# A change to a kernel

A Trainium2 kernel in Tile. Each change is traced through the code before it is run; then its result is given, and at the end why.

## The inputs

From the reference program:

~~~python
D_MODEL = 1024
BATCH = 1
SEQ = 1024
DEPTH = 1
DEC_BATCH = 8
DEC_SEQ = 16
PAST_LEN = 128
CHUNK = 64
LEFT_CHUNKS = 8
ATTN_REACH = LEFT_CHUNKS * CHUNK
N_HEADS_A = 8
HEAD_DIM_A = 64
D_A = N_HEADS_A * HEAD_DIM_A
REL_CLIP = 128
N_REL = 2 * REL_CLIP + 1
MLP_CHUNK = 128
N_GROUPS_B = 4
D_B = 512
GROUP_DIM_B = D_B // N_GROUPS_B
D_FF = ((8 * D_MODEL // 3 + 255) // 256) * 256
CONV_W = 3
N_BRANCH = 2
D_IN = 3 * D_A + 2 * D_B + N_BRANCH * D_MODEL
EPS = 1e-6
kernel_name = 'streaming_band_attn_spatial_gating_convffn'
_first_inputs = setup_inputs
_narrow_inputs = setup_inputs
~~~

The reference program's inputs, by name, type and shape:

~~~text
x_prompt: float32 [1, 1024, 1024]
x_sample: float32 [8, 16, 1024]
cache_attn_k: float32 [1, 8, 128, 8, 64]
cache_attn_v: float32 [1, 8, 128, 8, 64]
cache_ffn_conv: float32 [1, 8, 2, 2816]
c_prompt: float32 [1, 1024]
c_sample: float32 [8, 1024]
norm1_g: float32 [1, 1024]
norm2_g: float32 [1, 1024]
w_ada: float32 [1, 1024, 6144]
b_ada: float32 [1, 6144]
w_in: float32 [1, 1024, 4608]
q_norm_g: float32 [1, 64]
k_norm_g: float32 [1, 64]
rel_bias: float32 [1, 8, 257]
v_norm_g: float32 [1, 512]
w_spatial: float32 [1, 4, 128, 128]
b_spatial: float32 [1, 4, 128]
w_out_a: float32 [1, 512, 1024]
w_out_b: float32 [1, 512, 1024]
w_out: float32 [1, 1024, 1024]
w_ffn_in: float32 [1, 1024, 5632]
ffn_conv_w: float32 [1, 3, 2816]
ffn_conv_b: float32 [1, 2816]
w_ffn_out: float32 [1, 2816, 1024]
~~~

## The kernel

This version passes the check below. Parts that the changes do not touch are left out, as marked.

~~~python
from contextlib import ExitStack
from itertools import zip_longest
import concourse.bass as bass
import concourse.tile as tile
from concourse import mybir
from concourse._compat import with_exitstack
from concourse.masks import make_identity
F32 = mybir.dt.float32
F32R = mybir.dt.float32r
AF = mybir.ActivationFunctionType
ALU = mybir.AluOpType
AX = mybir.AxisListType
P = 128
D = 1024
KD = D // P
SEQ = 1024
NTP = SEQ // P
NT = NTP + 1
TOK = NT * P
CH = 384
NC = TOK // CH
QB = TOK // 4
DB, DS = 8, 16
H, DH = 8, 64
DA = H * DH
NPAIR = H // 2
NREL = 257
BAND = 640
DFF = 2816
NF = DFF // P
EPS = 1e-6
NEG = -1.0e30
@with_exitstack
def tile_layer(ctx: ExitStack, tc: tile.TileContext, io):
    nc = tc.nc
    pe, act, dve, pool, sp = nc.tensor, nc.scalar, nc.vector, nc.gpsimd, nc.sync
    ctx_h = ExitStack()
    const = ctx.enter_context(tc.tile_pool(name="const", bufs=1))
    xp = ctx.enter_context(tc.tile_pool(name="xp", bufs=1))
    wp = ctx.enter_context(tc.tile_pool(name="wp", bufs=9))
    wst = ctx.enter_context(tc.tile_pool(name="wst", bufs=5))
    slot = ctx.enter_context(tc.tile_pool(name="slot", bufs=14))
    psums = ctx.enter_context(ExitStack())
    banks = {}
    def psum_phase(mm, tp, s):
        psums.close()
        pl = psums.enter_context(tc.tile_pool(name=f"psum{mm}{tp}{s}", bufs=1, space=bass.MemoryType.PSUM))
        banks.update(pool=pl, mm=mm, tp=tp, s=s)
    psum_phase(3, 3, 1)
    dram = ctx.enter_context(tc.tile_pool(name="dram", bufs=1, space=bass.MemoryType.DRAM))
    def dap(t, off, ap):
        return bass.AP(tensor=t.tensor, offset=t.offset + off, ap=ap)
    def stile(n, name, dt=F32):
        t = slot.tile([P, 1152], dt, tag="s", name=name)
        return t[:, :n]
    def mmps(name, n=512):
        return banks["pool"].tile([P, 512], F32, tag="mm", name=name, bufs=banks["mm"])[:, :n]
    def tpps(name, n=512):
        return banks["pool"].tile([P, 512], F32, tag="tp", name=name, bufs=banks["tp"])[:, :n]
    def sps2(name):
        return banks["pool"].tile([P, 2, 512], F32, tag="s", name=name, bufs=banks["s"])
    def split(hi, lo, src, eng=None):
        act.activation(hi, src, AF.Copy)
        (eng or dve).tensor_tensor(lo, src, hi.bitcast(F32), ALU.subtract)
    def load_w(src, shape, name, eng=None):
        n = 1
        for s in shape:
            n *= s
        st = wst.tile([P, 512], F32, tag="wst", name=f"{name}s")
        dst = st[:, :n]
        if len(shape) == 2:
            dst = dst.rearrange("p (a b) -> p a b", a=shape[0])
        if len(shape) == 3:
            dst = dst.rearrange("p (c a b) -> p c a b", c=shape[0], a=shape[1])
            for i in range(shape[0]):
                sp.dma_start(dst[:, i], src[:, i])
        else:
            sp.dma_start(dst, src)
        w = wp.tile([P, 2, 512], F32R, tag="w", name=name)
        split(w[:, 0, :n], w[:, 1, :n], st[:, :n], eng)
        return w
    def mm3(ps, pairs):
        n = len(pairs)
        for i, (ah, al, bh, bl) in enumerate(pairs):
            pe.matmul(ps, lhsT=ah, rhs=bh, start=(i == 0), stop=False)
            pe.matmul(ps, lhsT=ah, rhs=bl, start=False, stop=False)
            pe.matmul(ps, lhsT=al, rhs=bh, start=False, stop=(i == n - 1))
    def mm_tok(ps, xT, w, t, n):
        c, o = divmod(t * P, CH)
        hi, lo = xT[0][c], xT[1][c]
        mm3(ps, [(hi[:, k, o:o + P], lo[:, k, o:o + P], w[k][:, 0, :n], w[k][:, 1, :n]) for k in range(len(w))])
    def mm_feat(ps, xT, w, o, c):
        hi, lo = xT[0][c], xT[1][c]
        mm3(ps, [(w[k][:, 0, o:o + P], w[k][:, 1, o:o + P], hi[:, k, :], lo[:, k, :]) for k in range(len(w))])
    def new_xT(name):
        return [[xp.tile([P, KD, CH], F32R, tag=f"x{a}{c}", name=f"{name}{a}{c}") for c in range(NC)] for a in range(2)]
    ident = const.tile([P, P], F32, name="ident")
    make_identity(nc, ident)
    mhalf = const.tile([P, 4], F32, name="mhalf")
    pool.memset(mhalf, -0.5)
    def rstd_of(ss, n, width, pl, name):
        r = pl.tile([P, n], F32, tag=f"rs{n}", name=name, bufs=3)
        pool.tensor_scalar(r, ss, 1.0 / width, EPS, ALU.mult, ALU.add)
        pool.tensor_tensor(r, r, mhalf[:, 0:n], ALU.pow)
        return r
    NPAR = 2 * KD + KD + KD + 4 * NF + 1
    parT = const.tile([P, P], F32, name="parT")
    G2 = const.tile([P, KD, 9], F32, name="G2")
    S2 = const.tile([P, KD, 9], F32, name="S2")
    ada_d = dram.tile([3, P, 512], F32, name="ada_d")
    mb_d = dram.tile([KD, P, TOK], F32, name="mb_d")
    ga_d = dram.tile([KD, P, TOK], F32, name="ga_d")
    x1_d = dram.tile([TOK, D], F32, name="x1_d")
    aT_d = [dram.tile([P, TOK], F32, name=f"aT_d{f}") for f in range(NF)]
    rel_d = dram.tile([H, 512], F32, name="rel_d")
    relx_d = dram.tile([H, P, 512], F32, name="relx_d")
    x_p = io["x_prompt"].rearrange("b s d -> (b s) d")
    x_s = io["x_sample"].rearrange("b s d -> (b s) d")
    def xrows(t):
        return x_p[t * P:(t + 1) * P, :] if t < NTP else x_s
    w_in = io["w_in"][0]
    w_ada = io["w_ada"][0]
    cond = ctx_h.enter_context(tc.tile_pool(name="cond", bufs=1))
    cT = cond.tile([P, KD, 32], F32, name="cT")
    bp = ctx_h.enter_context(tc.tile_pool(name="bp", bufs=1))
    G1 = bp.tile([P, KD, 9], F32, name="G1")
    S1 = bp.tile([P, KD, 9], F32, name="S1")
    craw = stile(D, "craw")
    parr = cond.tile([P, P], F32, name="parr")
# ... lines 130 to 132 left out
    def load_x(c):
        buf = xp.tile([P, 3, D], F32, tag=f"x{c}2", name=f"xin{c}") if c < 2 else None
        for t in range(3 * c, 3 * c + 3):
            xts[t] = stile(D, f"x{t}") if buf is None else buf[:, t - 3 * c, :]
            sp.dma_start(xts[t], xrows(t))
            little()
            yield
    small = []
    def little():
        if small:
            sp.dma_start(*small.pop(0))
    def feat_rows(t):
        return t.rearrange("o (f p) -> (o f) p", p=P)
# ... lines 146 to 148 left out
    for src, n in rowsrc:
# ... lines 150 to 153 left out
    def load_ada(q):
        for u in (0, 2, 1, 3):
            dst = stile(D, f"adaw0_{q}_{u}").rearrange("p (k n) -> p k n", k=4)
            c0 = (u // 2) * D + q * 256
            r0 = (u % 2) * 512
            sp.dma_start(dst, w_ada[r0:r0 + 512, c0:c0 + 256].rearrange("(k r) n -> r k n", k=4))
            little()
            ada_u[q, u] = dst
            yield
    def both(*gens):
        for _ in zip_longest(*gens):
            pass
    both(load_ada(0), load_x(0))
    def load_block(src, n0, n, name, nk=KD, eng=None):
        return [load_w(src[k * P:(k + 1) * P, n0:n0 + n], [n], f"{name}_{k}", eng) for k in range(nk)]
    def load_pairs(src, n0, name, nk=KD):
        w = []
        for k in range(0, nk, 2):
            t = load_w(src[k * P:(k + 2) * P, n0:n0 + 256].rearrange("(k r) n -> r k n", k=2), [2, 256], f"{name}_{k}")
            w += [t[:, :, 0:256], t[:, :, 256:512]]
        return w
# ... lines 175 to 177 left out
    ps = tpps("cps")
# ... lines 179 to 181 left out
    def normalise(xt, pl, jk, nm):
        ss = pl.tile([P, 1], F32, tag="ss", name=f"{nm}ss", bufs=4)
        act.activation(jk, xt, AF.Square, accum_out=ss)
        r = rstd_of(ss, 1, D, pl, f"{nm}r")
        dve.tensor_scalar(xt, xt, r, None, ALU.mult)
    def transpose_k(c, k, xs, nm):
        ps = tpps(f"{nm}ps{c}_{k}", CH)
        for i in range(3):
            pe.transpose(ps[:, i * P:(i + 1) * P], xs[i][:, k * P:(k + 1) * P], ident)
        return ps
    def modulate(xT, c, k, x, G, S, pl, nm, tag="modt", bufs=3):
        npr = CH if c < NC - 1 else CH - P
        t = pl.tile([P, CH], F32, tag=tag, name=f"{nm}t{c}_{k}", bufs=bufs)
        hi, lo = xT[0][c][:, k, :], xT[1][c][:, k, :]
# ... lines 196 to 221 left out
    def ada_T(sb, g):
        pst = tpps(f"adat{g}")
        for b in range(4):
            pe.transpose(pst[:, b * P:(b + 1) * P], sb[:, b * P:(b + 1) * P], ident)
        return pst.rearrange("p (b j r) -> p j b r", b=4, j=4)
    def bc9(v):
        return v.unsqueeze(2).to_broadcast([P, KD, 9])
    h1T = new_xT("h1T")
    wv = []
    NE = 5
    vbps = [mmps(f"vbps{t}") for t in range(3)]
    jps = sps2("jps").rearrange("p a b -> p (a b)")
    def mm_tok_k(ps, xT, w, t, k, n):
        c, o = divmod(t * P, CH)
        ah, al = xT[0][c][:, k, o:o + P], xT[1][c][:, k, o:o + P]
        pe.matmul(ps, lhsT=ah, rhs=w[:, 0, :n], start=(k == 0), stop=False)
        pe.matmul(ps, lhsT=ah, rhs=w[:, 1, :n], start=False, stop=False)
        pe.matmul(ps, lhsT=al, rhs=w[:, 0, :n], start=False, stop=(k == KD - 1))
    def vb_early(q, c):
        for k in (2 * q, 2 * q + 1):
            for t in range(3 * c, min(3 * c + 3, NE)):
                mm_tok_k(vbps[t], h1T, wv[k], t, k, 512)
    def load_wv(q):
        for k in (2 * q, 2 * q + 1):
            wv.append(load_w(w_in[k * P:(k + 1) * P, 2048:2560], [512], f"wv_{k}", pool))
    def ada_mm(q):
        ps = tpps(f"adaps0_{q}", P)
        for k in range(KD):
            for j in range(4):
                pe.matmul(ps[32 * j:32 * j + 32, :], lhsT=cT[:, k, :], rhs=ada_u[q, 2 * (j // 2) + k // 4][:, k % 4, (j % 2) * P:(j % 2 + 1) * P], start=(k == 0), stop=(k == KD - 1))
        return ps
    def shift_scale(q, ps):
        sb = bp.tile([P, P], F32, tag="adasb", name=f"adasb0_{q}", bufs=2)
        dve.tensor_copy(sb, ps)
        pst = tpps(f"adat0_{q}", P)
        pe.transpose(pst, sb, ident)
        pv = pst.rearrange("p (j r) -> p j r", j=4)
        qs = slice(2 * q, 2 * q + 2)
        def per_feature(v):
            return v[:, qs].unsqueeze(2).to_broadcast([P, 2, 9])
        dve.tensor_tensor(G1[:, qs, :], pv[:, 2:4, 0:9], per_feature(adab[:, KD:]), ALU.add)
        dve.tensor_tensor(G1[:, qs, :], G1[:, qs, :], per_feature(n1g), ALU.mult)
        dve.tensor_tensor(S1[:, qs, :], pv[:, 0:2, 0:9], per_feature(adab[:, 0:KD]), ALU.add)
    def modulate_q(c, q):
        for k in (2 * q, 2 * q + 1):
            modulate(h1T, c, k, xk[c][k], G1, S1, bp, "h1")
    xk = []
    ps0 = ada_mm(0)
    ps = tpps("parps")
# ... lines 271 to 278 left out
    qgc = const.tile([P, 1], F32, name="qgc")
# ... lines 280 to 334 left out
    if True:
        vg = bp.tile([P, 512], F32, name="vg")
        sp.dma_start(vg, dap(io["v_norm_g"], 0, [[0, P], [1, 512]]))
        bsp = bp.tile([P, 4, P], F32, name="bsp")
# ... lines 339 to 341 left out
        wsT = bp.tile([P, 4, P], F32, name="wsT")
        ps = tpps("wsps")
# ... lines 344 to 347 left out
        wss = bp.tile([P, 4, P], F32, name="wss")
# ... lines 349 to 352 left out
        def mix_tile(t, vn):
            ws = wsT if t < NTP else wss
            mp = tpps(f"mixps{t}")
            for g in range(4):
                pe.matmul(mp[:, g * P:(g + 1) * P], lhsT=vn[:, g * P:(g + 1) * P], rhs=ws[:, g, :], start=True, stop=True)
            for g in range(4):
                md, ms, bs = mix[g][:, t * P:(t + 1) * P], mp[:, g * P:(g + 1) * P], bsp[:, g, :]
                if t == NTP:
                    md, ms = md.rearrange("p (b s) -> p b s", b=DB), ms.rearrange("p (b s) -> p b s", b=DB)
                    bs = bsp[:, g, 0:DS].unsqueeze(1).to_broadcast([P, DB, DS])
                dve.tensor_tensor(md, ms, bs, ALU.add)
# ... lines 364 to 371 left out
        for t in range(NT):
# ... lines 373 to 377 left out
            gv = bp.tile([P, 512], F32, tag="gv", name=f"gv{t}", bufs=2)
            act.activation(gv, ps, AF.Gelu_apprx_tanh)
            vn = bp.tile([P, 512], F32, tag="vn", name=f"vn{t}", bufs=2)
            ss = bp.tile([P, 1], F32, tag="ss", name=f"vss{t}", bufs=4)
# ... lines 382 to 391 left out
        for g in range(4):
# ... lines 393 to 395 left out
            for c in range(NC):
# ... lines 397 to 399 left out
                u = bp.tile([P, 512], F32, tag="gv", name=f"u{g}_{c}", bufs=2)[:, :CH]
# ... lines 401 to 435 left out
        for _ in ada_steps:
# ... lines 437 to 439 left out
    with tc.tile_pool(name="atp", bufs=1) as atp:
        kg = atp.tile([P, DH], F32, name="kg")
# ... lines 442 to 447 left out
        def out_rows(new, cached, t, c0, n):
            if t < NTP:
                return io[new].rearrange("o b s h d -> (o b s) (h d)")[(t - 4) * P:(t - 3) * P, c0:c0 + n]
            return io[cached].rearrange("o b s h d -> (o b s) (h d)")[:, c0:c0 + n]
# ... lines 452 to 469 left out
        def project_qk(p):
# ... lines 471 to 476 left out
            ks[p] = kk
            def finish(t, qk):
                tp = mmps(f"qkt{p}_{t}")
                pe.transpose(tp[:, 0:P], qk[:, 0:P], ident)
                pe.transpose(tp[:, P:2 * P], qk[:, P:2 * P], ident)
                kt = tp[:, P:2 * P]
                made.add((p, t))
                if t == NTP:
                    act.activation(sqT[:, p, :], tp[:, 0:P], AF.Copy, scale=qgc)
                    dve.tensor_copy(skT[:, p, :], kt)
                    return
                ts_ = slice(t * P, (t + 1) * P)
                for e in range(2):
                    hs, os_ = halves(e)
                    act.activation(kk[e][hs, ts_], kt[hs], AF.Copy)
                    dve.tensor_tensor(kk[e][os_, ts_], kt[hs], kk[e][hs, ts_].bitcast(F32), ALU.subtract)
                assert p == 0 or (p - 1, t) in asked
                act.activation(qf[:, ts_], tp[:, 0:P], AF.Copy, scale=qgc)
            pend = []
            for t in range(NT):
                ps = mmps(f"qkps{p}_{t}", 2 * P)
                mm_tok(ps, h1T, w, t, 2 * P)
                qk = atp.tile([P, 2 * P], F32, tag="qk", name=f"qk{p}_{t}", bufs=3)
                act.activation(qk, ps, AF.Square)
                ss = atp.tile([P, 4], F32, tag="ss4", name=f"ss{p}_{t}", bufs=3)
# ... lines 502 to 515 left out
        def softmax_rows(s, ssum, m):
            dve.tensor_scalar(m, m, -1.0, None, ALU.mult)
            act.activation(s, s, AF.Exp, bias=m, accum_out=ssum)
            dve.reciprocal(ssum, ssum)
            dve.tensor_scalar(s, s, ssum, None, ALU.mult)
        def load_bias(p):
            bias = []
            for e in range(2):
                h = 2 * p + e
                b = atp.tile([P, BAND], F32, tag="bias", name=f"bias{h}", bufs=2)
                for i in range(2):
                    sp.dma_start(b[:, 192 * i:192 * (i + 1)], dap(rel_d, h * 512, [[0, P], [1, 192]]))
                sp.dma_start(b[:, 384:640], dap(relx_d, h * P * 512 + 254, [[511, P], [1, 256]]))
                pool.memset(b[0:64, 576:640], NEG)
                pool.memset(b[64:128, 0:64], NEG)
                bias.append(b)
            return bias
        def halves(e):
            return slice(64 * e, 64 * e + 64), slice(64 - 64 * e, 128 - 64 * e)
        qls = [atp.tile([P, 2, P], F32R, name=f"ql{i}") for i in range(2)]
        for ql in qls:
            pool.memset(ql.bitcast(F32), 0.0)
        def queries(p, t):
            qd = atp.tile([P, 2, P], F32R, tag="qd", name=f"qd{p}_{t}", bufs=2)
            ql = qls[t % 2]
            q = qf[:, t * P:(t + 1) * P]
            asked.add((p, t))
            act.activation(qd, q.unsqueeze(1).to_broadcast([P, 2, P]), AF.Copy)
            for e in range(2):
                hs, os_ = halves(e)
                pool.tensor_tensor(ql[hs, e, :], q[hs], qd[hs, e, :].bitcast(F32), ALU.subtract)
                dve.tensor_copy(qd[os_, e, :], q[hs])
            return qd, ql
        def attend(p, t, e, out):
# ... lines 550 to 556 left out
            L = min(BAND, (t + 1) * P)
# ... lines 558 to 568 left out
            s = atp.tile([P, BAND], F32, tag="sc", name=f"sc{p}_{t}_{e}", bufs=2)
            st = atp.tile([P, 4], F32, tag="st", name=f"st{p}_{t}_{e}", bufs=5)
# ... lines 571 to 573 left out
            pT = atp.tile([P, BAND], F32, tag="pT", name=f"pT{p}_{t}_{e}", bufs=3)
# ... lines 575 to 590 left out
        def sample_setup():
            qs = stile(DB * NPAIR * 32 + P, "qbd")
            bc, bn = qs[:, DB * NPAIR * 32:], atp.tile([P, DS], F32, name="bn")
# ... lines 594 to 603 left out
        def sample(b):
# ... lines 605 to 621 left out
            s = atp.tile([P, BAND], F32, tag="sc", name=f"ssc{b}", bufs=2)
            st = atp.tile([P, 4], F32, tag="st", name=f"sst{b}", bufs=5)
# ... lines 624 to 632 left out
            pT = atp.tile([P, BAND], F32, tag="pT", name=f"spT{b}", bufs=3)
# ... lines 634 to 640 left out
            ob = atp.tile([P, P], F32, tag="qk", name=f"sob{b}", bufs=3)
# ... lines 642 to 649 left out
        def gate_a(blk):
            wg = load_pairs(w_in, 2560 + 256 * blk, f"wga{blk}")
            for i in range(2):
                for c in range(NC):
                    ps = mmps(f"gaps{blk}_{i}_{c}", CH)
                    mm_feat(ps, h1T, wg, i * P, c)
                    g = wst.tile([P, 512], F32, tag="wst", name=f"ga{blk}_{i}_{c}")[:, :CH]
                    act.activation(g, ps, AF.Copy)
                    sp.dma_start(ga_d[2 * blk + i, :, c * CH:(c + 1) * CH], g)
                    yield
        for _ in project_v(0):
# ... lines 661 to 666 left out
        for _ in range(NT):
# ... lines 668 to 670 left out
        def rest(p):
            return [(qks[p], 0.3)] * 2
        def qk(p, n=NT):
            return [(qks[p], 2.7)] * n
        def gate(n):
            return [(gates, 3.9)] * n
# ... lines 677 to 681 left out
        live = []
        def step():
            for g in list(live):
                if next(g, live) is live:
                    live.remove(g)
# ... lines 687 to 706 left out
        while live:
            step()
    def gate_rows(g, j, gp, gs):
        base = (g * P + 32 * j) * 512
        sp.dma_start(gp, dap(ada_d, base, [[0, P], [1, 512]]))
        for b in range(DB):
            sp.dma_start(gs[DS * b:DS * (b + 1), :], dap(ada_d, base + (1 + b) * 512, [[0, DS], [1, 512]]))
# ... lines 714 to 716 left out
        hi, lo = stile(TOK, f"oah{p}", F32R), stile(TOK, f"oal{p}", F32R)
# ... lines 718 to 728 left out
    with tc.tile_pool(name="mp", bufs=1) as mp_:
        for j in range(KD):
# ... lines 731 to 737 left out
            for c in range(NC):
# ... lines 739 to 741 left out
                m = mp_.tile([P, CH], F32, tag="m", name=f"m{j}_{c}", bufs=3)
# ... lines 743 to 745 left out
    NV = 306
    def staged(name, n=512):
        return wst.tile([P, 512], F32, tag="wst", name=name)[:, :n]
    class Operands:
        def __init__(self, u):
            self.u, self.g, self.r = u, {}, {}
        def raws(self, names):
            for n in names:
                self.r[n] = stile(4 * QB, f"raw{n}{self.u}").rearrange("p (k n) -> p k n", k=4)
        def slots(self, names):
            for n in names:
                self.g[n] = [stile(4 * QB, f"op{n}{self.u}", F32R).rearrange("p (k n) -> p k n", k=4)]
        def chunks(self, c, names):
            ts = [xp.tile([P, 10, QB], F32R, tag=f"x{a}{c}", name=f"op{self.u}{a}{c}") for a in range(2)]
            for i, n in enumerate(names[:4]):
                self.g[n] = [ts[i // 2][:, 4 * (i % 2):4 * (i % 2) + 4, :]]
            self.g[names[4]] = [t[:, 8:10, :] for t in ts]
        def at(self, op, k):
            r = []
            for part in "hl":
                g = self.g[op + part]
                r.append(g[0][:, k, :] if len(g) == 1 else g[k // 2][:, k % 2, :])
            return r
        def sum(self, dst, x, y, op, a=0, b=QB):
            dve.tensor_tensor(*(self.r[n][:, :, a:b] for n in (dst, x, y)), op)
        def split(self, op, src):
            h, l, r = self.g[op + "h"], self.g[op + "l"], [self.r[src]]
            n = max(len(h), len(l))
            for i in range(n):
                hh, ll, rr = (g[i] if len(g) == n else g[0][:, 2 * i:2 * i + 2, :] for g in (h, l, r))
                act.activation(hh, rr, AF.Copy)
                dve.tensor_tensor(ll, rr, hh.bitcast(F32), ALU.subtract)
        def modulated(self, name, k, x, o, on_act=True):
            t = self.r[name][:, k % 4, o:o + x.shape[-1]]
            if on_act:
                act.activation(t, x, AF.Identity, bias=S2[:, k, 0:1], scale=G2[:, k, 0:1])
            else:
                dve.tensor_scalar(t, x, G2[:, k, 0:1], S2[:, k, 0:1], ALU.mult, ALU.add)
        def modulated_samples(self, name, h, x, o):
            t = self.r[name][:, :, o:o + P].rearrange("p k (b s) -> p k b s", b=DB)
            ks = slice(4 * h, 4 * h + 4)
            for v, src, op in ((G2, x.rearrange("p (k b s) -> p k b s", k=4, b=DB), ALU.mult), (S2, t, ALU.add)):
                dve.tensor_tensor(t, src, v[:, ks, 1:9].unsqueeze(3).to_broadcast([P, 4, DB, DS]), op)
    def x1_T(ts, k, nm):
        ps = tpps(f"h2ps{nm}_{k}", P * len(ts))
        for i, t in enumerate(ts):
            pe.transpose(ps[:, i * P:(i + 1) * P], x1[t][:, k * P:(k + 1) * P], ident)
        return ps
    opnd = [Operands(0), Operands(1)]
    RAWS = ["11", "12", "21", "22"]
    SUMS = {"S1": ("S1", "21", "22", ALU.add), "S3": ("21", "11", "21", ALU.subtract), "S2": ("11", "S1", "11", ALU.subtract), "S4": ("12", "12", "11", ALU.subtract)}
    HOME = {"A11": "11", "A12": "12", "A22": "22", "S1": "S1", "S3": "21", "S2": "11", "S4": "12"}
    def sums(o, names, a=0, b=QB):
        for n in names:
            o.sum(*SUMS[n], a, b)
    def low_slot(o, n):
        o.slots([n + "l"])
        o.split(n, HOME[n])
    ORDER = [NTP] + list(range(NTP))
    def transposed(t, h):
        ps = tpps(f"h2psT{t}_{h}")
        for i in range(4):
            pe.transpose(ps[:, i * P:(i + 1) * P], x1[t][:, (4 * h + i) * P:(4 * h + i + 1) * P], ident)
        return ps
# ... lines 810 to 885 left out
    nrm = ctx.enter_context(tc.tile_pool(name="nrm", bufs=1))
    glast = nrm.tile([P, 512], F32, name="glast")
    ccT = nrm.tile([P, 3, P], F32, name="ccT")
# ... lines 889 to 894 left out
    ps = tpps("ccps")
# ... lines 896 to 901 left out
    ow = g1pool.enter_context(tc.tile_pool(name="ow", bufs=1))
    g1p, g1s = (ow.tile([P, D], F32, name=n) for n in ("g1p", "g1s"))
    junk2 = ow.tile([P, D], mybir.dt.bfloat16, name="junk2")
# ... lines 905 to 910 left out
    def up_weights(f, W):
# ... lines 912 to 917 left out
        b11, b12, b21, b22 = raw[0, 0], raw[0, 1], raw[1, 0], raw[1, 1]
        def put(name, src):
            w = wp.tile([P, 2, 512], F32R, tag="w", name=f"w{name}_{f}")
            split(w[:, 0, :], w[:, 1, :], src)
            W[name] = w
# ... lines 923 to 930 left out
        t2 = staged(f"t2_{f}")
# ... lines 932 to 948 left out
    W = [{} for _ in range(NF)]
    ws = [up_weights(f, W[f]) for f in range(NF)]
    by_hand = ctx.enter_context(ExitStack())
    by_hand.enter_context(tc.manual_schedule(engines={pe.engine, act.engine, dve.engine}))
    passes = [(0, ORDER[:5]), (1, ORDER), (0, ORDER[5:])]
    def wo_tiles(blk, i, wo):
        for k in range(KD):
            wo.append(load_w(w_o[k * P:(k + 1) * P, 512 * blk:512 * (blk + 1)], [512], f"wo{i}_{k}"))
            yield
# ... lines 958 to 963 left out
    def spend(a, d):
        credit["act"] -= a
        credit["dve"] -= d
    def fill_in(e):
        while e is not None and min(credit.values()) > 0:
            t, scaled, a, d = e
            if not ((scaled_at.get(t, 1 << 20) <= step_n) if scaled else halves_done[t] == 2):
                break
            spend(a, d)
            e = next(fill, None)
        return e
    def scale_tile(t, ss):
        r = rstd_of(ss, 1, D, nrm, f"x1n{t}r")
        later.append((step_n + 3, lambda: dve.tensor_scalar(x1[t], x1[t], r, None, ALU.mult)))
        scaled_at[t] = step_n + 5
    def square_tile(t):
        ss = nrm.tile([P, 1], F32, tag="ss", name=f"x1n{t}ss", bufs=4)
        act.activation(junk2, x1[t], AF.Square, accum_out=ss)
        later.append((step_n + 1, lambda: scale_tile(t, ss)))
    def do_later():
        for e in [e for e in later if e[0] <= step_n]:
            later.remove(e)
            e[1]()
# ... lines 987 to 989 left out
    for _ in loads[0]:
        pass
    for i, (blk, tiles) in enumerate(passes):
        for t in tiles:
            bs = slice(512 * blk, 512 * (blk + 1))
            xr = ow.tile([P, 512], F32, tag="xr", name=f"xr{blk}_{t}", bufs=4)
# ... lines 996 to 999 left out
            for k in range(KD):
# ... lines 1001 to 1006 left out
                last = t == tiles[-1]
                if (last and (i < 2 or k in (1, 3, 5))) or (t == tiles[-2] and k == KD - 1):
                    if next(loads[i + 1], loads) is not loads:
                        spend(0.63, 0.69)
                do_later()
                if i != 1 or not last:
                    item = fill_in(item)
                if i == 2 and last:
                    for _ in fill:
                        pass
                    if k >= 3:
                        next(pair1)
            gt = g1p if t < NTP else g1s
            dve.tensor_tensor(x1[t][:, bs], ps, gt[:, bs], ALU.mult)
            (pool if i == 0 else dve).tensor_tensor(x1[t][:, bs], x1[t][:, bs], xr, ALU.add)
            spend(0.0, 0.7 if i == 0 else 1.4)
            halves_done[t] += 1
            if (i, t) == (2, 5):
                item = next(fill)
            if halves_done[t] == 2:
                spend(1.25, 0.75)
                sp.dma_start(x1_d[t * P:(t + 1) * P, :], x1[t])
                later.append((step_n + 2, lambda t=t: square_tile(t)))
    while len(later) != 1 or later[0][0] - step_n > 4 or len(scaled_at) < NT:
        step_n += 1
        do_later()
    g1pool.close()
    fp = ctx.enter_context(tc.tile_pool(name="fp", bufs=1))
    def vtile(name, n=QB):
        return fp.tile([P, NV], F32, tag="v", name=name, bufs=16)[:, :n]
    wfo = io["w_ffn_out"][0]
    glv = glast[:, 0:18 * NF].rearrange("p (r f) -> p f r", f=NF)
    def product(ps, u, op, w, begin):
        n = 0
        for k in range(4):
            hi, lo = opnd[u].at(op, k)
            ks = slice(k * P, (k + 1) * P)
            for wj, x in ((0, hi), (0, lo), (1, hi)):
                pe.matmul(ps, lhsT=w[:, wj, ks], rhs=x, start=(begin and n == 0), stop=(n == 11), skip_group_check=True)
                n += 1
    halo = [None]
    def gate_rows_in(f, c, fill):
# ... lines 1049 to 1051 left out
        else:
            pool.tensor_copy(gp[:, 0:2], halo[0])
        npr = QB - P if c == 0 else QB
        halo[0] = gp[:, npr:npr + 2]
        fill(gp[:, 2:2 + npr], QB - npr, QB)
        sg = None
        if c == 0:
# ... lines 1059 to 1065 left out
    def conv(f, c, gp, sg, npr):
        w0, w1, w2, bb = convw[:, 0, f:f + 1], convw[:, 1, f:f + 1], convw[:, 2, f:f + 1], convb[:, f:f + 1]
        gc = vtile(f"gc{f}_{c}")
        parts = [(gp[:, 0:npr], gp[:, 1:npr + 1], gp[:, 2:npr + 2], gc[:, QB - npr:])]
        if sg is not None:
            parts.append((sg[:, :, 0:16], sg[:, :, 1:17], sg[:, :, 2:18], gc[:, :P].rearrange("p (b s) -> p b s", b=DB)))
        for a0, a1, a2, g in parts:
            act.activation(g, a0, AF.Identity, bias=bb, scale=w0)
            dve.scalar_tensor_tensor(g, a1, w1, g, ALU.mult, ALU.add)
            dve.scalar_tensor_tensor(g, a2, w2, g, ALU.mult, ALU.add)
        act.activation(gc, gc, AF.Gelu_apprx_tanh)
        return gc
    def gated(f, c, gc, up):
        dve.tensor_tensor(gc, gc, up, ALU.mult)
        sp.dma_start(aT_d[f][:, c * QB:(c + 1) * QB], gc)
    def unit(f, u, W):
        ca, cb = 2 * u, 2 * u + 1
        X, Y, Z = (mmps(f"{n}{f}_{u}", QB) for n in "XYZ")
        product(X, u, "A11", W["B11"], True)
        x1c = vtile(f"x1c{f}_{u}")
        act.activation(x1c, X, AF.Copy)
        yield
        product(Y, u, "A12", W["B21"], True)
        def sum_in(dst, a, b):
            y, x = Y[:, a:b], x1c[:, a:b]
            if len(dst.shape) == 3:
                y, x = (v.rearrange("p (b s) -> p b s", b=DB) for v in (y, x))
            dve.tensor_tensor(dst, y, x, ALU.add)
        gca = conv(f, ca, *gate_rows_in(f, ca, sum_in))
        yield
        product(X, u, "S2", W["T2"], False)
        u2 = vtile(f"u2{f}_{u}")
        act.activation(u2, X, AF.Copy)
        yield
        product(Z, u, "S1", W["T1"], True)
        yield
        product(X, u, "S3", W["T3"], False)
        u3 = vtile(f"u3{f}_{u}")
        act.activation(u3, X, AF.Copy)
        upb = vtile(f"upb{f}_{u}")
        dve.tensor_tensor(upb, Z, u3, ALU.add)
        yield
        product(X, u, "A22", W["T4"], False)
        def copy_in(dst, a, b):
            src = X[:, a:b]
            if len(dst.shape) == 3:
                src = src.rearrange("p (b s) -> p b s", b=DB)
            act.activation(dst, src, AF.Copy)
        gcb = conv(f, cb, *gate_rows_in(f, cb, copy_in))
        gated(f, cb, gcb, upb)
        yield
        product(Z, u, "S4", W["B22"], False)
        dve.tensor_tensor(u2, Z, u2, ALU.add)
        gated(f, ca, gca, u2)
        yield
    def plain_unit(f, u, W):
        for c, ops in ((2 * u, ("A11", "A12")), (2 * u + 1, ("A21", "A22"))):
            for half in (1, 2):
                ps = mmps(f"plain{f}_{c}_{half}", QB)
                product(ps, u, ops[0], W[f"B1{half}"], True)
                yield
                product(ps, u, ops[1], W[f"B2{half}"], False)
                if half == 1:
                    gc = conv(f, c, *gate_rows_in(f, c, lambda dst, a, b: act.activation(dst, ps[:, a:b], AF.Copy)))
                else:
                    gated(f, c, gc, ps)
                yield
    def conv_rows():
        tp = tpps("glt")
        for i in range(4):
            pe.transpose(tp[:, i * P:(i + 1) * P], glast[:, i * P:(i + 1) * P], ident)
        glo = staged("glo").rearrange("p (i n) -> p i n", i=4)
        dve.tensor_copy(glo, tp.rearrange("p (i n) -> p i n", i=4))
        cp = io["o_cp"].rearrange("o b j (f p) -> (o b j f) p", p=P)
        cs_ = io["o_cs"].rearrange("o b j (f p) -> (o b j f) p", p=P)
        n0 = 2 * NF
        sp.dma_start(cp, glo[0:n0, 0, :])
        sp.dma_start(cs_[0:P - n0, :], glo[n0:P, 0, :])
        for i in range(1, 4):
            n = min(P, 18 * NF - i * P)
            sp.dma_start(cs_[i * P - n0:i * P - n0 + n, :], glo[0:n, i, :])
    def down_steps():
        for g in range(3):
            ts = ORDER[3 * g:3 * g + 3]
            acc, ops = {}, {}
            def weights(f):
                a = load_w(aT_d[f][:, g * CH:(g + 1) * CH], [CH], f"a{g}_{f}")
                w = [load_w(wfo[f * P:(f + 1) * P, hf * 512:(hf + 1) * 512], [512], f"wfo{g}_{f}_{hf}") for hf in range(2)]
                ops[f] = a, w
            def step(f, t, hf):
                a, w = ops[f]
                o = slice(ts.index(t) * P, (ts.index(t) + 1) * P)
                if f == 0:
                    acc[t, hf] = mmps(f"fops{t}_{hf}")
                for i, (x, y) in enumerate(((0, 0), (0, 1), (1, 0))):
                    pe.matmul(acc[t, hf], lhsT=a[:, x, o], rhs=w[hf][:, y, :], start=(f == 0 and i == 0), stop=(f == NF - 1 and i == 2))
            weights(0)
            weights(1)
            for f in range(NF - 2):
                if f and f < NF - 3:
                    weights(f + 1)
                for t in ts:
                    for hf in range(2):
                        step(f, t, hf)
                        if g == 0 and f == 0:
                            yield
                if g == 0 and f == 3:
                    conv_rows()
                    g2p, g2s = stile(D, "g2p"), stile(D, "g2s")
                    for j in range(2):
                        gate_rows(2, 2 + j, g2p[:, 512 * j:512 * (j + 1)], g2s[:, 512 * j:512 * (j + 1)])
            for f in (NF - 2, NF - 1):
                weights(f)
            with tc.manual_schedule(engines={pe.engine}):
                for t in ts:
                    xr = stile(D, f"x1r{t}")
                    sp.dma_start(xr, x1_d[t * P:(t + 1) * P, :])
                    y = stile(D, f"y{t}")
                    gt = g2p if t < NTP else g2s
                    dst = io["o_yp"].rearrange("b s d -> (b s) d")[t * P:(t + 1) * P, :] if t < NTP else io["o_ys"].rearrange("b s d -> (b s) d")
                    for hf in range(2):
                        for f in (NF - 2, NF - 1):
                            step(f, t, hf)
                        n = 2 if t == ORDER[-1] and hf == 1 else 1
                        for i in range(n):
                            hs = slice(512 * hf + i * 512 // n, 512 * hf + (i + 1) * 512 // n)
                            dve.tensor_tensor(y[:, hs], acc[t, hf][:, i * 512 // n:(i + 1) * 512 // n], gt[:, hs], ALU.mult)
                            dve.tensor_tensor(y[:, hs], y[:, hs], xr[:, hs], ALU.add)
                            sp.dma_start(dst[:, hs], y[:, hs])
    prev = None
    for f in range(NF):
        nxt = ws[f + 1] if f + 1 < NF else iter(())
        for u in range(2):
            plain = (f, u) == (0, 1)
            g = plain_unit(f, u, W[f]) if plain else unit(f, u, W[f])
            for i in range(8 if plain else 5):
                next(g)
                if prev is not None and i < 2:
                    next(prev)
                if f == 0:
                    next(pair1)
                    if (u, i) == (0, 0):
                        later.pop()[1]()
                    if u == 0:
                        next(ws[0], None)
                if f == 1 and u == 0 and i < 3:
                    next(ws[1], None)
                if (u == 1 and i in (1, 5, 6, 7)) if f == 0 else u == 1 or i >= 3:
                    next(nxt, None)
                if (f, u) == (NF - 1, 1) and i >= 2:
                    next(down)
            prev = None if plain else g
        if f == 0:
            for _ in pair1:
                pass
            by_hand.close()
        if f == NF - 2:
            down = down_steps()
    for _ in range(2):
        next(prev)
        next(down)
    for _ in down:
        pass
_INS = ["x_prompt", "x_sample", "cache_attn_k", "cache_attn_v", "cache_ffn_conv", "c_prompt", "c_sample",
        "norm1_g", "norm2_g", "w_ada", "b_ada", "w_in", "q_norm_g", "k_norm_g", "rel_bias", "v_norm_g",
        "w_spatial", "b_spatial", "w_out_a", "w_out_b", "w_out", "w_ffn_in", "ffn_conv_w", "ffn_conv_b", "w_ffn_out"]
_OUTS = [("o_yp", (1, 1024, 1024)), ("o_ys", (8, 16, 1024)), ("o_kp", (1, 1, 512, 8, 64)), ("o_vp", (1, 1, 512, 8, 64)),
         ("o_cp", (1, 1, 2, 2816)), ("o_ks", (1, 8, 16, 8, 64)), ("o_vs", (1, 8, 16, 8, 64)),
         ("o_spv", (1, 8, 16, 4, 128)), ("o_cs", (1, 8, 2, 2816))]
def kernel(**inputs):
    import numpy as _np
    import concourse.bacc as _bacc
    from concourse.bass_utils import run_bass_kernel_spmd as _run
    nc = _bacc.Bacc("TRN2", target_bir_lowering=False, num_devices=1)
    arrays, io = {}, {}
    for name in _INS:
        a = _np.ascontiguousarray(inputs[name])
        arrays[f"in_{name}_dram"] = a
        io[name] = nc.dram_tensor(f"in_{name}_dram", a.shape, mybir.dt.from_np(a.dtype), kind="ExternalInput").ap()
    for name, shape in _OUTS:
        io[name] = nc.dram_tensor(f"{name}_dram", shape, F32, kind="ExternalOutput").ap()
    with tile.TileContext(nc, schedule_with_timeline_sim=True) as tc:
        tile_layer(tc, io)
    r = _run(nc, [arrays], core_ids=[0])
    return tuple(r.results[0][f"{name}_dram"] for name, _ in _OUTS)
~~~

## The check

Each version is built for the chip and then run in the instruction-level simulator with its race detector on. The run must end, and the outputs must be finite and agree with the reference within bounds. A version can fail by a data race, a semaphore race, a deadlock, NaN or inf, wrong values, a read of memory that it has not written, or a refusal by the build. The simulator fills memory that was never written with NaN and refuses most reads of bytes that still belong to an earlier tile. Tile gives a tile its slot at its first write; tiles of one tag take their slots in the order in which the code first writes them, while other ready work may be reordered; a deadlock over slots is found when the kernel is built. The race detector takes semaphore waits and drains, with what follows from them, as order. Queue order serves between TensorE's matmuls and transposes, except in the row-tile case below; on another engine it does not order a compute instruction's write after an earlier compute instruction's read, whatever the distance. It also counts as data races, when nothing orders them, two engines on one PSUM bank and 32-partition quadrant, reads included; two matmuls from different row tiles of one tiling mode into one bank and quadrant; and two Pool instructions in which different Q7 cores both read or both write the same 16 partitions, the cores being counted from each operand's start partition. A wait on an engine's compute instruction covers its earlier compute instructions. Most reads of SBUF or PSUM bytes last written under another tensor's name are refused, padding included.

## Change 1, to the kernel above

~~~diff
--- before.py
+++ after.py
@@ -111,7 +111,10 @@
     mb_d = dram.tile([KD, P, TOK], F32, name="mb_d")
     ga_d = dram.tile([KD, P, TOK], F32, name="ga_d")
     x1_d = dram.tile([TOK, D], F32, name="x1_d")
-    aT_d = [dram.tile([P, TOK], F32, name=f"aT_d{f}") for f in range(NF)]
+    aT_d = [dram.tile([P, SEQ], F32, name=f"aT_d{f}") for f in range(NF)]
+    NK = NF // 2
+    t1_d = [dram.tile([P, 512], F32, name=f"t1_d{k}") for k in range(NK)]
+    t2_d = [dram.tile([P, 512], F32, name=f"t2_d{k}") for k in range(NK)]
     rel_d = dram.tile([H, 512], F32, name="rel_d")
     relx_d = dram.tile([H, P, 512], F32, name="relx_d")
     x_p = io["x_prompt"].rearrange("b s d -> (b s) d")
@@ -1031,7 +1034,8 @@
         step_n += 1
         do_later()
     g1pool.close()
-    fp = ctx.enter_context(tc.tile_pool(name="fp", bufs=1))
+    ffn = ctx.enter_context(ExitStack())
+    fp = ffn.enter_context(tc.tile_pool(name="fp", bufs=1))
     def vtile(name, n=QB):
         return fp.tile([P, NV], F32, tag="v", name=name, bufs=16)[:, :n]
     wfo = io["w_ffn_out"][0]
@@ -1077,7 +1081,25 @@
         return gc
     def gated(f, c, gc, up):
         dve.tensor_tensor(gc, gc, up, ALU.mult)
-        sp.dma_start(aT_d[f][:, c * QB:(c + 1) * QB], gc)
+        if c == 0:
+            asT[f] = fp.tile([P, 2, P], F32R, tag="as", name=f"as{f}", bufs=2)
+            split(asT[f][:, 0, :], asT[f][:, 1, :], gc[:, :P])
+            gc = gc[:, P:]
+        sp.dma_start(aT_d[f][:, max(c * QB - P, 0):(c + 1) * QB - P], gc)
+    asT, acc_s, raw_s = {}, [], {}
+    def sample_down(f, hf):
+        if f == 0:
+            acc_s.append(tpps(f"sm{hf}"))
+        st = staged(f"ws{f}_{hf}")
+        sp.dma_start(st, wfo[f * P:(f + 1) * P, hf * 512:(hf + 1) * 512])
+        w = wp.tile([P, 2, 512], F32R, tag="w", name=f"wsm{f}_{hf}")
+        split(w[:, 0, :], w[:, 1, :], st)
+        raw_s[hf] = st
+        for i, (x, y) in enumerate(((0, 0), (0, 1), (1, 0))):
+            pe.matmul(acc_s[hf], lhsT=asT[f][:, x, :], rhs=w[:, y, :], start=(f == 0 and i == 0), stop=(f == NF - 1 and i == 2), skip_group_check=True)
+        if hf and f < NK:
+            pool.tensor_tensor(st, st, raw_s[0], ALU.subtract)
+            sp.dma_start(t1_d[f], st)
     def unit(f, u, W):
         ca, cb = 2 * u, 2 * u + 1
         X, Y, Z = (mmps(f"{n}{f}_{u}", QB) for n in "XYZ")
@@ -1144,54 +1166,145 @@
         for i in range(1, 4):
             n = min(P, 18 * NF - i * P)
             sp.dma_start(cs_[i * P - n0:i * P - n0 + n, :], glo[0:n, i, :])
-    def down_steps():
-        for g in range(3):
-            ts = ORDER[3 * g:3 * g + 3]
-            acc, ops = {}, {}
-            def weights(f):
-                a = load_w(aT_d[f][:, g * CH:(g + 1) * CH], [CH], f"a{g}_{f}")
-                w = [load_w(wfo[f * P:(f + 1) * P, hf * 512:(hf + 1) * 512], [512], f"wfo{g}_{f}_{hf}") for hf in range(2)]
-                ops[f] = a, w
-            def step(f, t, hf):
-                a, w = ops[f]
-                o = slice(ts.index(t) * P, (ts.index(t) + 1) * P)
-                if f == 0:
-                    acc[t, hf] = mmps(f"fops{t}_{hf}")
-                for i, (x, y) in enumerate(((0, 0), (0, 1), (1, 0))):
-                    pe.matmul(acc[t, hf], lhsT=a[:, x, o], rhs=w[hf][:, y, :], start=(f == 0 and i == 0), stop=(f == NF - 1 and i == 2))
-            weights(0)
-            weights(1)
-            for f in range(NF - 2):
-                if f and f < NF - 3:
-                    weights(f + 1)
-                for t in ts:
-                    for hf in range(2):
-                        step(f, t, hf)
-                        if g == 0 and f == 0:
-                            yield
-                if g == 0 and f == 3:
-                    conv_rows()
-                    g2p, g2s = stile(D, "g2p"), stile(D, "g2s")
-                    for j in range(2):
-                        gate_rows(2, 2 + j, g2p[:, 512 * j:512 * (j + 1)], g2s[:, 512 * j:512 * (j + 1)])
-            for f in (NF - 2, NF - 1):
-                weights(f)
-            with tc.manual_schedule(engines={pe.engine}):
-                for t in ts:
-                    xr = stile(D, f"x1r{t}")
-                    sp.dma_start(xr, x1_d[t * P:(t + 1) * P, :])
-                    y = stile(D, f"y{t}")
-                    gt = g2p if t < NTP else g2s
-                    dst = io["o_yp"].rearrange("b s d -> (b s) d")[t * P:(t + 1) * P, :] if t < NTP else io["o_ys"].rearrange("b s d -> (b s) d")
-                    for hf in range(2):
-                        for f in (NF - 2, NF - 1):
-                            step(f, t, hf)
-                        n = 2 if t == ORDER[-1] and hf == 1 else 1
-                        for i in range(n):
-                            hs = slice(512 * hf + i * 512 // n, 512 * hf + (i + 1) * 512 // n)
-                            dve.tensor_tensor(y[:, hs], acc[t, hf][:, i * 512 // n:(i + 1) * 512 // n], gt[:, hs], ALU.mult)
-                            dve.tensor_tensor(y[:, hs], y[:, hs], xr[:, hs], ALU.add)
-                            sp.dma_start(dst[:, hs], y[:, hs])
+    KINDS = [("A11", "B11"), ("A12", "B21"), ("S2", "T2"), ("S1", "T1"), ("S3", "T3"), ("A22", "T4"), ("S4", "B22")]
+    def down():
+        dn = ctx.enter_context(tc.tile_pool(name="dn", bufs=1))
+        g2p, g2s = (dn.tile([P, D], F32, name=n) for n in ("g2p", "g2s"))
+        xs = [xp.tile([P, 3, SEQ], F32, tag=f"x{a}{c}", name=f"ar{c}{a}") for c in range(NC) for a in range(2)]
+        rows = [xs[f // 3][:, f % 3, :] if f < 18 else stile(SEQ, f"ar{f}") for f in range(NF)]
+        s1 = [stile(SEQ, f"ar_s{i}") for i in range((NK + 1) // 2)]
+        kept = {n: [stile(SEQ, f"{n}{i}") for i in range(2)] for n in ("c", "u")}
+        def keep(n, i):
+            return kept[n][i // 2][:, 512 * (i % 2):512 * (i % 2 + 1)]
+        def block(n, k):
+            if n == "S1":
+                return s1[k // 2][:, 512 * (k % 2):512 * (k % 2 + 1)]
+            return rows[k + (NK if n[1] == "2" else 0)][:, 512 * (n[0] == "2"):512 * (n[0] == "2") + 512]
+        def load_a(n, k):
+            f = k + (NK if n[1] == "2" else 0)
+            c = 512 * (n[0] == "2")
+            sp.dma_start(block(n, k), aT_d[f][:, c:c + 512])
+        HOMES = {"A11": "11", "A12": "12", "A22": "22", "S1": "S1", "S2": "11", "S3": "21", "S4": "12"}
+        ops, X, Z = {}, [], []
+        def weight_rows(n, k):
+            f = k + (NK if n[0] == "2" else 0)
+            c = 512 * (n[1] == "2")
+            return wfo[f * P:(f + 1) * P, c:c + 512]
+        def get(src, nm, second=False):
+            t = dn.tile([P, 512], F32, tag="sub", name=nm, bufs=3) if second else staged(nm)
+            sp.dma_start(t, src)
+            return t
+        def prepare(j, k):
+            A, B = KINDS[j]
+            if j == 0:
+                load_a("11", k)
+                load_a("12", k)
+            if j == 1:
+                load_a("21", k)
+                load_a("22", k)
+            if B[0] == "B":
+                t = get(weight_rows(B[1:], k), f"d{B}_{k}")
+            elif B == "T1":
+                t = get(t1_d[k], f"d{B}_{k}")
+            else:
+                x, y = {"T2": (weight_rows("22", k), t1_d[k]), "T3": (weight_rows("22", k), weight_rows("12", k)), "T4": (weight_rows("21", k), t2_d[k])}[B]
+                t, t2 = get(x, f"d{B}_{k}"), get(y, f"d{B}y_{k}", True)
+                pool.tensor_tensor(t, t, t2, ALU.subtract)
+                if B == "T2":
+                    sp.dma_start(t2_d[k], t)
+            w = wp.tile([P, 2, 512], F32R, tag="w", name=f"dw{j}_{k}")
+            split(w[:, 0, :], w[:, 1, :], t)
+            b11, b12, b21, b22, bs1 = (block(n, k) for n in ("11", "12", "21", "22", "S1"))
+            if j == 1:
+                pool.tensor_tensor(bs1, b21, b22, ALU.add)
+            if A == "S2":
+                dve.tensor_tensor(b11, bs1, b11, ALU.subtract)
+            if A == "S3":
+                dve.tensor_tensor(b21, b22, b11, ALU.subtract)
+            if A == "S4":
+                dve.tensor_tensor(b12, b12, b11, ALU.subtract)
+            a = wp.tile([P, 2, 512], F32R, tag="w", name=f"da{j}_{k}")
+            split(a[:, 0, :], a[:, 1, :], block(HOMES[A], k))
+            ops[j, k] = a, w
+        def x1_rows(t, hf):
+            r = dn.tile([P, 512], F32, tag="x1r", name=f"x1r{t}_{hf}", bufs=3)
+            sp.dma_start(r, x1_d[t * P:(t + 1) * P, 512 * hf:512 * (hf + 1)])
+            return r
+        def y_rows(t):
+            return io["o_yp"].rearrange("b s d -> (b s) d")[t * P:(t + 1) * P, :] if t < NTP else io["o_ys"].rearrange("b s d -> (b s) d")
+        def finish(j, i):
+            lo, hi = slice(0, 512), slice(512, 1024)
+            c, u = keep("c", i), keep("u", i)
+            if j == 0:
+                act.activation(c, X[i], AF.Copy)
+            if j == 1:
+                r = x1_rows(i, 0)
+                dve.tensor_tensor(c, Z[i], c, ALU.add)
+                dve.tensor_tensor(c, c, g2p[:, lo], ALU.mult)
+                pool.tensor_tensor(c, c, r, ALU.add)
+                sp.dma_start(y_rows(i)[:, lo], c)
+            if j == 2:
+                r = x1_rows(i, 1)
+                act.activation(u, X[i], AF.Copy)
+                pool.tensor_tensor(u, u, g2p[:, hi], ALU.mult)
+                pool.tensor_tensor(u, u, r, ALU.add)
+            if j == 4:
+                r = x1_rows(i + 4, 1)
+                act.activation(c, X[i], AF.Copy)
+                dve.tensor_tensor(c, Z[i], c, ALU.add)
+                dve.tensor_tensor(c, c, g2p[:, hi], ALU.mult)
+                pool.tensor_tensor(c, c, r, ALU.add)
+                sp.dma_start(y_rows(i + 4)[:, hi], c)
+            if j == 5:
+                r = x1_rows(i + 4, 0)
+                dve.tensor_tensor(c, X[i], g2p[:, lo], ALU.mult)
+                dve.tensor_tensor(c, c, r, ALU.add)
+                sp.dma_start(y_rows(i + 4)[:, lo], c)
+            if j == 6:
+                n = 2 if i == 3 else 1
+                for p in range(n):
+                    a, b = 512 * p // n, 512 * (p + 1) // n
+                    dve.tensor_tensor(c[:, a:b], Z[i][:, a:b], g2p[:, 512 + a:512 + b], ALU.mult)
+                    dve.tensor_tensor(c[:, a:b], c[:, a:b], u[:, a:b], ALU.add)
+                    sp.dma_start(y_rows(i)[:, 512 + a:512 + b], c[:, a:b])
+        def multiply(j, k, i):
+            a, w = ops[j, k]
+            ps = (X if j in (0, 2, 4, 5) else Z)[i]
+            o = slice(i * P, (i + 1) * P)
+            for n, (x, y) in enumerate(((0, 0), (0, 1), (1, 0))):
+                pe.matmul(ps, lhsT=a[:, x, o], rhs=w[:, y, :], start=(j in (0, 1, 3) and k == n == 0), stop=(k == NK - 1 and n == 2), skip_group_check=True)
+            if k == NK - 1:
+                finish(j, i)
+        def samples_out():
+            for j in range(2):
+                gate_rows(2, 2 + j, g2p[:, 512 * j:512 * (j + 1)], g2s[:, 512 * j:512 * (j + 1)])
+            for hf in range(2):
+                cs = slice(512 * hf, 512 * (hf + 1))
+                r, y = x1_rows(NTP, hf), keep("u", hf)
+                dve.tensor_tensor(y, acc_s[hf], g2s[:, cs], ALU.mult)
+                dve.tensor_tensor(y, y, r, ALU.add)
+                sp.dma_start(y_rows(NTP)[:, cs], y)
+        steps = [(j, k) for j in range(len(KINDS)) for k in range(NK)]
+        AHEAD, TAIL = 3, 4
+        for e in steps[:AHEAD]:
+            prepare(*e)
+        X += [mmps(f"dX{i}") for i in range(4)]
+        for n, (j, k) in enumerate(steps[:-TAIL]):
+            if n + AHEAD < len(steps):
+                prepare(*steps[n + AHEAD])
+            if (j, k) == (1, 0):
+                Z += [mmps(f"dZ{i}") for i in range(2)] + [tpps(f"dZ{i}") for i in range(2, 4)]
+            for i in range(4):
+                multiply(j, k, i)
+            if n == 1:
+                samples_out()
+            if n == 3:
+                conv_rows()
+        prepare(*steps[-1])
+        with tc.manual_schedule(engines={pe.engine}):
+            for i in range(4):
+                for e in steps[-TAIL:]:
+                    multiply(*e, i)
     prev = None
     for f in range(NF):
         nxt = ws[f + 1] if f + 1 < NF else iter(())
@@ -1210,22 +1323,21 @@
                         next(ws[0], None)
                 if f == 1 and u == 0 and i < 3:
                     next(ws[1], None)
+                if f and u == 0 and i in (2, 3):
+                    sample_down(f - 1, i - 2)
                 if (u == 1 and i in (1, 5, 6, 7)) if f == 0 else u == 1 or i >= 3:
                     next(nxt, None)
-                if (f, u) == (NF - 1, 1) and i >= 2:
-                    next(down)
             prev = None if plain else g
         if f == 0:
             for _ in pair1:
                 pass
             by_hand.close()
-        if f == NF - 2:
-            down = down_steps()
-    for _ in range(2):
-        next(prev)
-        next(down)
-    for _ in down:
+    for _ in prev:
         pass
+    for hf in range(2):
+        sample_down(NF - 1, hf)
+    ffn.close()
+    down()
 _INS = ["x_prompt", "x_sample", "cache_attn_k", "cache_attn_v", "cache_ffn_conv", "c_prompt", "c_sample",
         "norm1_g", "norm2_g", "w_ada", "b_ada", "w_in", "q_norm_g", "k_norm_g", "rel_bias", "v_norm_g",
         "w_spatial", "b_spatial", "w_out_a", "w_out_b", "w_out", "w_ffn_in", "ffn_conv_w", "ffn_conv_b", "w_ffn_out"]
~~~

### Trace

1. The diff, hunk by hunk.
 - `aT_d` shrinks to `[P, SEQ]`. `NK = 11`, `t1_d[k]` and `t2_d[k]` (DRAM, `[P, 512]`) are new.
 - `fp` moves into an ExitStack `ffn`.
 - `gated`: for c == 0 the 128 sample columns go to `asT[f]` (tag "as", 2 buffers) and the rest to `aT_d` with columns shifted by P. New `sample_down` uses tags "tp", "wst", "w".
 - `down_steps` becomes `down`: pool `dn`, six `xp` tiles, 14 `stile`s, seven products of 11 steps, PSUM lists X and Z.
 - Driver: `sample_down(f - 1, i - 2)` at u == 0, i in (2, 3). The tail drains `prev`, closes `ffn` and calls `down()`.

2. Columns of `aT_d`. `max(c * QB - P, 0):(c + 1) * QB - P` with QB = 288 gives 0:160, 160:448, 448:736 and 736:1024. The source for c = 0 is `gc[:, P:]`, 160 wide; the others are 288. All 1024 columns are written, and `conv` places samples in `gc[:, :P]`, so the split takes the right ones.

3. Is `asT[f]` written before `sample_down(f)`? `unit` yields seven times: five in its own loop and two as `prev` at i = 0, 1 of the next unit. `gated(f, 0, ...)` runs before the seventh, at u = 1, i = 1 of the same f. This holds for f = 0 too, where the plain unit follows. The read comes at f+1, u = 0, i = 2. For f = 21 it comes after the drain. At most two "as" tiles are alive.

4. Does "wst" (5 buffers) lock while `raw_s[0]` is held from i = 2 to i = 3? `next(nxt, None)` at u = 0 needs i >= 3 and follows `sample_down` in the body, so no `up_weights` step lies between the halves. At f = 1, `next(ws[1], None)` at i = 2 runs before `sample_down`. `up_weights` is partly left out, but its seven calls per f fall outside the pair. Two "wst" tiles are held.

5. Tag "w", 9 buffers. At f, u = 0, i = 2 the seven weights of `unit` (B11, B21, T2, T1, T3, T4, B22) of f are live; those of f-1 had their last use at i = 1. Two sample weights make nine, and each is last read in the matmuls right after its split. Later, T4 and B22 of f plus seven of f+1 again make nine. No cycle follows.

6. PSUM. The removed code kept six "mm" accumulators live, so mm is at least 6; with eight banks tp is at most 2. The phase line is not printed. `acc_s` needs two "tp" banks at once, and the old text does not prove two; 6 and 2 is the split that fills the eight banks. Then X takes 4 mm, Z takes 2 mm and 2 tp. `samples_out` (n = 1) reads `acc_s` last, `conv_rows` (n = 3) takes one tp after that, and Z is first written at n = 11. `pair1`, the earlier tp user, is exhausted at f = 0. The order in the code lets each bank free.

7. Start flags. `acc_s[hf]` starts at f == 0, i == 0 only, and each half owns a bank. In `multiply` start is true at k = n = 0 for j = 0 (X), 1 (Z), 3 (Z). The Trainium skill, PSUM, says a matmul without the flag adds where the bit is set; j = 2, 4, 5 add to X and j = 6 to Z. Restarting Z at j = 3 follows `finish(1, i)`, whose DVE read Tile tracks as write-after-read.

8. Algebra. `t1_d` is B12 - B11 (`st` of hf = 1 minus `raw_s[0]`, f < 11). T2 = B22 - T1, T3 = B22 - B12, T4 = B21 - T2. In place: S1 = A21 + A22; `b11` becomes S1 - A11; `b21` becomes A22 - S2 = A11 - A21; `b12` becomes A12 - S2. Then X is P1, U2, U3, and U3 - A22(T2 - B21), which is C21. Z gives P2 for C11, then S1T1, used in C22 at j = 4, then plus S4B22, with U2 held in `u`: C12. `finish` writes C11, C22, C21, C12 to rows i, i+4, i+4, i with halves lo, hi, lo, hi. These agree.

9. Is a block overwritten before its split? A11 is split at j = 0 and overwritten at j = 2; A12 at j = 1 and 6; A21 is read into S1 at j = 1 and overwritten at j = 4; A22 stays. Loads: "11", "12" in j = 0, "21", "22" in j = 1, before any read. Each of the 22 rows has both column halves loaded.

10. Slots in `down`. `rows` uses xs for f < 18 (3·1024·4 = 12288 bytes, equal to KD·CH·4), then 4 stiles; `s1` 6; `kept` 4: 14 of 14. No other `stile` is made there and earlier holders are last used before `down`. Tag "w": three steps ahead, two tiles each, is 6, rising to 8; the tail holds steps 73..76, again 8 of 9. "sub" and "x1r" tiles are consumed in the call that makes them.

11. SBUF bytes per partition. xp 6·12288 = 73728; wp 36864; wst 10240; slot 14·4608 = 64512: 185344. const printed: 512 + 32 + 512 + 288 + 288 + 32 = 1664, padded to 32. nrm: 2048 + 1536 + 128 + 96 = 3808. fp: 16·1248 = 19968 plus "as" 2048. The total is 212832 against 212992 (208 KiB, the approximate figure of the Trainium skill, SBUF). Against that approximate figure it just fits, with almost nothing to spare; tiles on unprinted lines could alter that, and the total cannot be settled further. `dn` later needs 8192 + 6144 + 6144 = 20480, less than the 22016 of the closed `fp`.

12. Pool nesting: after `fp` no pool is opened in `ctx` before `ffn.close()`, so `fp` is the last opened. Tile orders `dn` writes behind `fp` accessors, including the stores from `gc`.

13. Buffer reuse in `finish`. `keep("u", hf)` serves `samples_out` at n = 1 and is rewritten at j = 2; `c` is stored at j = 1, 4, 5 before each rewrite. Tile tracks the DMA reads. `g2p` is filled at n = 1 and first read at j = 1, k = 10.

14. Engine legality. Pool operands (`st`, `t`, `bs1`, `u`, `c`, `r` among them) are all SBUF, which the Trainium skill, PSUM, demands of GpSimd. DVE adds take at most one PSUM input each. Matmul operands are F32R tiles written by `split`. DRAM round trips through `t1_d`, `t2_d`, `aT_d` are store before load in the code, on tracked tiles.

15. Tail. `steps[:-4]` covers n = 0..72 and prepares up to 75; `prepare(*steps[-1])` adds 76. The last four are all j = 6, k = 7..10, and `finish(6, i)` comes at k = 10 for each i.

16. Weighing: no step ended in a fault. The riskiest new access is the reuse of "tp" banks by `acc_s`, then `glt`, then Z, closed by `samples_out` at n == 1 ahead of `(j, k) == (1, 0)`. The remaining doubt is the space sum of step 11 and the unprinted phase of step 6. The forecast is a pass.

Verdict before the run: it passes the check (chance of passing: 77 in 100).

### Result

The version passed the check. It also gave the right result on a Trainium2 chip.

## Why change 1 passed

A near version deadlocked:

~~~text
DeadlockException: Deadlock detected!
Tile ar00_15951 (needed by I-15971, InstDMACopy from kernel.py::1186) is waiting for a slot of tag 'x00' of pool 'xp' (bufs=1); all of that tag's slots are held by op000_8985.
Tile ws0_1_9877 (needed by I-9878, InstDMACopy from kernel.py::1094) is waiting for a slot of tag 'wst' of pool 'wst' (bufs=5); all of that tag's slots are held by b2_00_9865, b2_01_9867, b2_10_9869, b2_11_9871, ws0_0_9845.
If the tiles on a line above must be live at the same time, raise bufs= for their tag or give some of them another tag.
  line 1359, in kernel: with tile.TileContext(nc, schedule_with_timeline_sim=True) as tc:
~~~

From that version to this one:

~~~diff
--- before.py
+++ after.py
@@ -1324,8 +1324,8 @@
                 if f == 1 and u == 0 and i < 3:
                     next(ws[1], None)
+                if f and u == 0 and i in (2, 3):
+                    sample_down(f - 1, i - 2)
                 if (u == 1 and i in (1, 5, 6, 7)) if f == 0 else u == 1 or i >= 3:
                     next(nxt, None)
-                if f and u == 0 and i in (2, 3):
-                    sample_down(f - 1, i - 2)
             prev = None if plain else g
         if f == 0:
~~~

The tightest place is tag "wst", five buffers, while `raw_s[0]` keeps the hf = 0 sample row alive. Its last reader is `pool.tensor_tensor(st, st, raw_s[0], ALU.subtract)`, which also needs the hf = 1 row, so both must hold slots together.

In the passing loop `if f and u == 0 and i in (2, 3): sample_down(f - 1, i - 2)` stands before `next(nxt, None)`. At u = 0 `nxt` starts at i = 3, so both halves claim their slots before `up_weights` of the next f asks for any.

The near version had the call after it. At f = 1, i = 3 the generator for f = 2 stepped between the halves. The message lists b2_00, b2_01, b2_10, b2_11 and ws0_0 as all five holders, with ws0_1 waiting. ws0_0 cannot be released without ws0_1. The b2 tiles likely wait for later work such as `t2 = staged(f"t2_{f}")`, whose slot comes after ws0_1 in code order; some of those lines are left out. The wait of ar00 for op000's slot is likely downstream of this stall.

The deciding rule, from the stated behaviour of Tile and the message: tiles of one tag take slots in the order of their first writes in the code, and a cycle is found at build. The near version made no program; the passing one also ran correctly on the chip.

The trace in hindsight. Step 4 decided it: it asked whether "wst" locks while `raw_s[0]` is held, and closed on `sample_down` standing before `next(nxt, None)`, the line the near version moves. It did not count that four more staging tiles there would make six for five slots.

Step 6 rested on the unprinted bank split and on the unprinted `pair1`; step 11 left almost no bytes to spare, and unprinted tiles. The pass settles both: the banks and the SBUF space sufficed. The sums recount: 185344 + 1664 + 3808 + 22016 = 212832, and 14 stiles in step 10. Step 4 also used the left-out `up_weights` only through its call sites.

To carry over. When a helper called in two steps keeps a staging tile of a shared tag from the first call to the second, check which generators draw on that tag between the calls in code order, and count their tiles against `bufs`.
